# A change to a kernel

A Trainium2 kernel in raw Bass. Each change is traced through the code before it is run; then its result is given, and at the end why.

## The inputs

From the reference program:

~~~python
D_MODEL = 1024
BATCH = 1
SEQ = 512
DEPTH = 2
GRID_W = 64
D_MIX = D_MODEL
ATTN_WIDTH = D_MIX // 2
SSD_WIDTH = D_MIX - ATTN_WIDTH
HEAD_DIM = 64
N_Q_HEADS = ATTN_WIDTH // HEAD_DIM
N_KV_HEADS = 2
KV_WIDTH = N_KV_HEADS * HEAD_DIM
Q_BLOCK = 128
ROPE_THETA = 10000.0
ROPE_AXIS_DIM = HEAD_DIM // 2
SSD_HEAD_DIM = 64
SSD_HEADS = SSD_WIDTH // SSD_HEAD_DIM
SSD_GROUPS = 2
D_STATE = 128
D_CONV = 5
CONV_PAD = D_CONV // 2
CHUNK = 128
CONV_CH = SSD_WIDTH + 2 * SSD_GROUPS * D_STATE
DT_MIN = 0.001
DT_MAX = 0.1
D_IN_PROJ = ATTN_WIDTH + 2 * KV_WIDTH + SSD_WIDTH + CONV_CH + 2 * SSD_HEADS
D_FF = -(-8 * D_MODEL // (3 * 256)) * 256
EPS = 1e-6
DEPTH_2 = 1
HG_HEADS = 8
HG_HEAD_DIM = 128
HG_WIDTH = HG_HEADS * HG_HEAD_DIM
HG_CHUNK = 64
LRU_WIDTH = D_MODEL
LRU_HEADS = 8
LRU_HEAD_DIM = LRU_WIDTH // LRU_HEADS
LRU_CONV = 4
LRU_C = 8.0
CONV_WIDTH = D_MODEL
CONV_KERNEL = 31
N_BRANCH = 3
D_FF_2 = 2816
_first_inputs = second_inputs
_narrow_inputs = second_inputs
def setup_inputs(seed=0):
    out = dict(first_inputs(seed))
    for name, value in second_inputs(seed + 1).items():
        if name != "x":
            out[name + "_2"] = value
    return out
def setup_inputs(seed=0):
    import zlib
    import numpy as np
    out = dict(_drawn_inputs(seed))
    spreads = {}
    factors = {'q_norm_w': 8.0,
     'k_norm_w': 8.0,
     'cv_dw_b_2': 3.15,
     'cv_ln_g_2': 5.155,
     'cv_ln_b_2': 5.108}
    for name, (base, spread) in spreads.items():
        noise = np.random.default_rng([zlib.crc32(name.encode()), seed]).standard_normal(out[name].shape)
        drawn = base * np.exp(spread * noise) if base else spread * noise
        out[name] = __import__('jax').numpy.asarray(drawn.astype(out[name].dtype))
    for name, factor in factors.items():
        out[name] = (out[name] * factor).astype(out[name].dtype)
    return out
~~~

## The kernel

This version passes the check below. Parts that the changes do not touch are left out, as marked.

~~~python
import numpy as np
import concourse.bass as bass
from concourse import mybir
F32 = mybir.dt.float32
F32R = mybir.dt.float32r
U8 = mybir.dt.uint8
ALU = mybir.AluOpType
ACT = mybir.ActivationFunctionType
AX = mybir.AxisListType.X
P = 128
T = 512
D = 1024
DT = 8
FT = 22
NH = 8
CH = 4
RAW = 4
# ... lines 18 to 23 stand in the diff
MIX_PART = {"hf": 1024, "hq": 0, "hg": 3072, "ca": 6144, "cb": 7168}
MIX_ORDER = [(what, j + i) for j in range(0, 6, 2) for group in (("hf",), ("hq",), ("hg",), ("ca", "cb")) for i in range(2) for what in group]
MIX_ORDER += [(what, j) for group in (("hf", "hq", "hg"), ("ca", "cb")) for j in (6, 7) for what in group]
IN_ORDER = (4, 0, 10, 11, 12, 13, 14, 15, 1, 2, 3, 16, 17)
TINY = 2.0 ** -63
NORM_FFN = (1, 3, 5, 7)
ADD_FFN = (1, 3, 4, 6)
ADD_SCALE = (1.0, 1.0, 1.0, 1.0, 0.5, 1.0, 0.5)
AFTER_FFN = {2: 0, 5: 1, 6: 2, 8: 3}
AFTER_NORM = {1: 2, 3: 5, 5: 6, 7: 8}
# ... lines 34 to 42 stand in the diff
def plan():
    s = []
    def fm(name, i, c0, rows=((0, DT),)):
        for r0, nr in rows:
            s.append((name, i, r0, nr, c0, P))
    def tm(name, i, c0):
        for r0 in range(0, DT, 2):
            s.append((name, i, r0, 2, c0, 512))
    down = ((0, 8), (8, 8), (16, 6))
# ... lines 52 to 110 left out
SIGNALS = (
    "act_bsig act_bt act_ca act_cbsig act_chain act_conv0 act_cv0 act_cvout act_cvsilu act_dexp act_half act_spread "
    "act_ex act_exp act_fk act_ga act_gact act_gelu act_gln act_gm act_gsilu act_gsq act_high act_lx "
    "act_mu act_prs act_own act_pt act_qsilu act_raw act_root5 act_rooted act_silu act_sof act_square act_tanh act_v act_xb0 "
    "act_xhigh act_uhi act_xsilu act_xta act_yv act_yz act_zsilu dve_acc dve_add dve_cen dve_chain dve_conv dve_cscale "
    "dve_cu dve_da dve_dt dve_gd dve_gi dve_goff dve_gs dve_gt dve_gyb dve_hv dve_low dve_low0 act_high0 dve_mask "
# ... lines 117 to 123 stand in the diff
    "rmm": (("pe", 0.86),), "swap": (("sp", 1.8),), "kdup": (("sp", 3.0),), "xT": (("pe", 0.45),), "bT": (("pe", 0.45),), "dtT": (("pe", 0.45),),
    "vT": (("pe", 0.45),), "zT": (("pe", 0.45),), "cums": (("pe", 0.6),), "st": (("pe", 0.87),), "sc": (("pe", 0.45),),
    "run": (("pe", 0.9),), "runa": (("dve", 0.75),), "runb": (("dve", 0.75),), "dec": (("pe", 1.0),), "off": (("pe", 0.87),), "yt": (("pe", 1.75),), "ytc": (("act", 0.6),), "yb": (("pe", 0.45),), "qk": (("pe", 1.2),), "pT": (("pe", 0.45),),
    "pv": (("pe", 0.95),), "lp": (("pe", 0.65),), "near": (("pe", 0.45),), "far": (("pe", 0.9),), "ro": (("pe", 2.1),), "romm": (("pe", 0.86),),
    "gates": (("pe", 1.72),), "mean": (("pe", 0.86),), "cmm": (("pe", 0.86),), "macc": (("dve", 0.7),), "cacc": (("dve", 0.7),),
    "high": (("act", 1.04),), "uhi": (("act", 0.71),), "hhi": (("act", 0.62),), "sq": (("act", 0.61),), "root": (("act", 1.4),),
    "silu": (("act", 0.6),), "fhi": (("act", 0.62),), "zsilu": (("act", 0.65),), "conv0": (("act", 0.69),),
    "xsilu": (("act", 0.69),), "raw": (("act", 0.61),), "v": (("act", 1.0),), "rsq": (("act", 0.6),),
    "rroot": (("act", 1.35),), "xta": (("act", 0.75),), "bt": (("act", 0.61),), "ex": (("act", 0.7),),
# ... lines 133 to 139 left out
    "low": (("dve", 1.23),), "ulo": (("dve", 0.75),), "scale": (("dve", 0.75),), "hlo": (("dve", 0.7),), "acc": (("dve", 0.7),),
    "gs": (("dve", 0.7),), "mul": (("dve", 0.7),), "flo": (("dve", 0.7),), "add": (("dve", 1.5),), "xscale": (("dve", 0.75),),
    "conv": (("dve", 3.2),), "dt": (("dve", 0.5),), "rcs": (("dve", 1.5),), "rope": (("dve", 1.4),), "xtd": (("dve", 0.7),),
    "dta": (("dve", 0.3), ("act", 0.5), ("dve", 0.2), ("act", 0.3), ("dve", 1.0)), "dte": (("dve", 0.4),),
    "xd": (("dve", 0.7),), "stadd": (("dve", 1.0),), "mask": (("dve", 0.7),), "xc": (("dve", 1.4),),
    "w": (("dve", 0.7),), "ya": (("pool", 1.1),), "goff": (("dve", 1.5),), "gyb": (("dve", 1.5),), "zout": (("dve", 0.7),),
    "yz": (("act", 0.65), ("dve", 0.75)), "max": (("dve", 0.7),), "nrm": (("dve", 0.2),), "prs": (("act", 0.66),),
    "yv": (("act", 0.35), ("dve", 0.35)), "hv": (("dve", 0.75),),
    "cu": (("dve", 0.7),), "rf": (("dve", 1.1),), "tots": (("dve", 1.8),), "up": (("dve", 0.75),),
# ... lines 149 to 160 stand in the diff
}
AHEAD = 1.0
PR_OF = [i % 3 if i < 8 else (3, 4, 2, 0, 1)[(i - 8) % 5] for i in range(4 * NH)]
PR_BEFORE = {i: max(k for k in range(i) if PR_OF[k] == PR_OF[i]) for i in range(4 * NH) if PR_OF[i] in PR_OF[:i]}
TOKEN_BLOCKS = (((0, 0), (1, 0), (2, 0), (3, 0)), ((0, 1), (0, 2), (0, 3), (1, 1)),
                ((1, 2), (1, 3), (2, 1), (3, 1)), ((2, 2), (3, 2), (2, 3), (3, 3)))
class Order:
# ... lines 168 to 173 left out
        self.bank, self.after = {}, {}
        self.emptied, self.bank_end, self.held = {b: [] for b in range(8)}, [0.0] * 8, set()
# ... lines 176 to 178 left out
        self.slot_of, self.final, self.low, self.rhs, self.token = {}, {}, {}, {}, {}
        self.x = {}
        self.x_now = [("xload", j) for j in range(DT)]
        self.chains, self.filler, self.pace = [], [], 0.1
    def add(self, *step):
        group = GROUP.get(step[0], step[0])
        self.count[group] = self.n[step] = self.count.get(group, 0) + 1
        self.steps.append(step)
        t = self.now
        if FUNCTIONS.get(step[0], self.functions) != self.functions:
            self.functions = FUNCTIONS[step[0]]
            self.engine_end["act"] += 1.28
        for engine, us in TIMES.get(step[0], ()):
            t = self.engine_end[engine] = max(t, self.engine_end[engine]) + us
            if engine == "pe":
                self.now = t
            t += HANDOVER
        self.end[step] = t
        return step
    def take(self, key, ring="main"):
        self.run(lambda: any(b not in self.held for b in self.ring[ring]))
        b = min((b for b in self.ring[ring] if b not in self.held), key=lambda b: self.bank_end[b])
        self.held.add(b)
        self.bank[key], self.after[key] = b, self.emptied[b]
    def free(self, key, *evictions):
        b = self.bank[key]
        self.held.discard(b)
        self.emptied[b] = list(evictions)
        self.bank_end[b] = max(self.end[step] for _, step in evictions)
# ... lines 208 to 216 left out
    def split(self, k, high):
        yield from self.until(high)
        self.low[k] = self.add("low", k)
        self.load()
    def slot(self, name, i, r0, c0):
        k = self.next_slot
        self.next_slot += 1
        s = self.slots[k]
        assert s[:3] + (s[4],) == (name, i, r0, c0), (s, name, i, r0, c0)
        self.advance()
        self.run(lambda: k in self.low)
        return k
    def release(self):
        self.used += 1
        self.advance()
    def spawn(self, chain):
        self.chains.append([self.now, chain])
# ... lines 234 to 239 left out
    def beat(self):
        while any(c[0] <= self.now for c in self.chains):
            self.resume(min(self.chains, key=lambda c: c[0]))
            self.fill(self.now)
        self.fill(self.now)
# ... lines 245 to 268 left out
    def added(self, *steps):
        while any(s not in self.n for s in steps):
            yield 0.1
    def room(self, count=1, ring="side"):
        while sum(b not in self.held and self.bank_end[b] <= self.now for b in self.ring[ring]) < count:
            yield 0.1
# ... lines 275 to 277 left out
        for r0, nr in rows:
# ... lines 279 to 285 left out
        self.final[p] = k
# ... lines 287 to 306 left out
        for r0 in range(0, DT, 2):
# ... lines 308 to 316 left out
        self.final[p] = k
# ... lines 318 to 327 left out
    def new_x(self, m, j):
# ... lines 329 to 332 left out
        self.x["sq", m, j] = x
        self.add("sq", m, j)
        if m != 8:
            self.add("ulo", m, j)
        if j > 0 and (m, j) != (8, DT - 1):
            self.add("acc", m, j)
    def sum_ahead(self):
        yield ("acc", 8, DT - 2)
        yield from self.room()
        self.take(("sum", 8, 0), "side")
        self.add("sumx", 8)
    def mean_square(self, m):
        yield from self.until(("acc", m, DT - 1))
        count = 2 if m in (*TOKEN_NORM, 5) else 1
        if m == 5:
            yield 1.6
        yield from self.room(count)
        for t in range(count):
            self.take(("sum", m, t), "side")
        yield self.add("sum", m)
        done = self.add("root", m)
# ... lines 354 to 363 left out
        self.x_now[j] = self.add("add", a, j)
# ... lines 365 to 368 left out
    def ffn(self, f, gate, up, down, i, up0):
# ... lines 370 to 374 left out
        for j in range(FT):
# ... lines 376 to 381 left out
            self.free(("up", f, j), ("dve_mul", self.add("mul", f, j)))
            self.add("fhi", f, j)
            self.add("flo", f, j)
            if m == 5 and 4 <= j < 4 + DT:
# ... lines 386 to 393 stand in the diff
            yield from self.until(("rmm", l, t - 1))
        yield self.add("rsq", l, t)
        yield from self.room()
        self.take(("rmm", l, t), "side")
        yield self.add("rmm", l, t)
        if t > 0:
            yield from self.until(("rope", l, t - 1))
        root = self.add("rroot", l, t)
# ... lines 402 to 415 left out
    def head_chunk(self, l, i):
# ... lines 417 to 423 left out
        exp = self.add("exp", l, i)
# ... lines 425 to 466 left out
    def conv(self, l, j):
# ... lines 468 to 472 left out
        done = self.add("conv", l, j)
# ... lines 474 to 512 left out
    def ssd_states(self, l):
# ... lines 514 to 518 left out
        ex = self.add("ex", l)
# ... lines 520 to 522 left out
        for d in range(2):
            done = self.add("xd", l, 0, d)
        yield done
        for n in range(3):
            yield from self.room(2)
            for d in range(2):
                self.take(("st", l, n, d), "side")
                done = self.add("st", l, n, d)
# ... lines 531 to 534 left out
            for d in range(2):
                done = self.add("stadd", l, n, d)
# ... lines 537 to 539 left out
    def ssd_decay(self, l):
# ... lines 541 to 551 left out
        for c in range(CH):
# ... lines 553 to 558 left out
            for i in range(4):
                dexp = self.add("dexp", l, c, i)
# ... lines 561 to 641 left out
        self.ring.update(main=(4, 5, 6), side=(0, 1, 2, 3, 7))
# ... lines 643 to 656 left out
        self.ring.update(main=tuple(range(8)), side=tuple(range(8)))
# ... lines 658 to 667 left out
        self.ring.update(main=(0, 1, 2, 3), side=(4, 5, 6, 7))
# ... lines 669 to 693 left out
    def crossed(self, j):
# ... lines 695 to 719 left out
        root = self.add("roroot", j)
# ... lines 721 to 812 left out
    def center(self):
# ... lines 814 to 832 left out
        root = self.add("croot")
# ... lines 834 to 881 left out
        self.ring.update(main=(0, 1, 2, 3, 4, 5), side=(6, 7))
# ... lines 883 to 887 left out
        self.ring.update(main=(0, 1, 2, 3), side=(4, 5, 6, 7))
# ... lines 889 to 943 left out
    def whole(self):
# ... lines 945 to 955 left out
        for j in range(0, DT, 2):
# ... lines 957 to 967 left out
            for kind, i in (("sq", j - 2), ("sq", j - 1), ("acc", j - 2), ("acc", j - 1)):
                if i > 0 or i == 0 and kind == "sq":
                    self.add(kind, 0, i)
        for kind, i in (("sq", DT - 2), ("sq", DT - 1), ("acc", DT - 2), ("acc", DT - 1)):
            self.add(kind, 0, i)
        self.next_split = SPL
        for _ in range(RAW):
            self.load()
        for l in range(2):
# ... lines 977 to 988 stand in the diff
    o = Order().whole()
    n = o.n
    at, nvec = columns()
# ... lines 992 to 999 left out
    X = sb("X", 0, [DT, T])
    WR = sb("WR", 16, [RAW, SLOT])
    WHI = sb("WHI", 32, [SPL, SLOT], F32R)
    WLO = sb("WLO", 48, [SPL, SLOT], F32R)
    CON = sb("CON", 64, [7, P])
# ... lines 1005 to 1015 left out
    ACC = sb("ACC", 204, [T])
    SQF, SQ, HF = two_by_two("SQF", 74)
    RS = sb("RS", 82, [T])
    HHI = sb("HHI", 84, [DT, T], F32R)
    HLO = sb("HLO", 100, [DT, T], F32R)
    YHI = sb("YHI", 116, [DT, T], F32R)
    YLO = sb("YLO", 132, [DT, T], F32R)
    FHI = sb("FHI", 116, [FT, T], F32R)
    FLO = sb("FLO", 160, [FT, T], F32R)
# ... lines 1025 to 1029 left out
    XBC = sb("XBC", 164, [DT, T])
# ... lines 1031 to 1069 left out
    MLO = sb("MLO", 148, [DT, T], F32R)
    MHI = sb("MHI", 164, [DT, T], F32R)
    CVA = sb("CVA", 148, [2, T])
# ... lines 1073 to 1092 left out
    PS = [nc.alloc_psum_tensor(f"PS{i}", [P, 512], F32) for i in range(8)]
    IDN, ONES, BONES, TRIF, TRIB, UP, LOW = (CON[:, i, :] for i in range(7))
    def vec(name, i=0, n=1):
        return VEC[:, at[name] + i:at[name] + i + n]
    S = {name: nc.alloc_semaphore(name) for name in SIGNALS}
    s_head, s_con, s_rope, s_hb, s_out, s_spill, s_lim, s_part, s_keys = (nc.alloc_semaphore(x) for x in ("s_head", "s_con", "s_rope", "s_hb", "s_out", "s_spill", "s_lim", "s_part", "s_keys"))
# ... lines 1099 to 1106 left out
    for _, _, _, nr, _, ncol in o.slots:
        offset.append(offset[-1] + P * nr * ncol)
    def norm_weight(m, j):
        if m == 5:
            return W45[:, j:j + 1]
        return VEC[:, NORM_COLUMN[m] + j:NORM_COLUMN[m] + j + 1]
    def rooted(q, m):
        if m == 5:
            q.wait_ge(S["dve_root5"], 2)
        else:
            q.wait_ge(S["act_rooted"], n["root", m])
    def col(l, name, i=0, count=1):
        return VEC[:, at[name, l] + i:at[name, l] + i + count]
    def slot_tiles(k):
        part = slice(0 if k else 512, o.slots[k][3] * o.slots[k][5])
        return WR[:, k % RAW, part], WHI[:, k % SPL, part], WLO[:, k % SPL, part]
    def weights(k):
        size = o.slots[k][3] * o.slots[k][5]
        hi, lo = WHI[:, k % SPL, 0:size], WLO[:, k % SPL, 0:size]
        return (x.rearrange("p (r c) -> p r c", r=o.slots[k][3]) for x in (hi, lo))
# ... lines 1127 to 1143 left out
        def wait_ge(self, sem, value):
            if self.passed.get(id(sem), 0) < value:
                self.passed[id(sem)] = value
                self.engine.wait_ge(sem, value)
    def weights_split(q, k):
        q.wait_ge(S["dve_low"], n[o.low[k]])
    def emptied(q, key):
        for signal, step in o.after[key]:
            q.wait_ge(S[signal], n[step])
    def done(q, p):
        q.wait_ge(S["pe_slot"], o.final[p] + 1)
    def done_chunk(q, p, c):
        if c == CH - 1:
            q.wait_ge(S["pe_slot"], o.final[p] + 1)
        else:
            q.wait_ge(S["pe_token"], (CH - 1) * (DT // 2 * o.token[p] + DT // 2 - 1) + c + 1)
    def x_ready(q, made):
        kind, i, *j = made if made[0] != "xload" else (made[0], 0, made[1])
        if kind == "xload":
            q.wait_ge(s_x[j[0]], 16)
        elif kind == "back":
            q.wait_ge(s_back[j[0]], 16 * (i + 1))
        elif kind == "add":
            q.wait_ge(S["dve_add"], n[made])
        else:
            q.wait_ge(S["dve_xscale"], n[made])
    def tensor_engine(e):
# ... lines 1171 to 1177 left out
        q.wait_ge(S["dve_warm"], 1)
        for _ in range(3):
            e.matmul(PS[7][:, :], WARM[:, 0:P], WARM[:, :], start=True, stop=True)
        for step in o.steps:
            kind, *a = step
            if kind == "row":
                p, r = a
                k, i, nr = o.slot_of[p, r]
                out = PS[o.bank[p]][:, :]
                hi, lo = weights(k)
                first, final = r == 0, k == o.final[p] and i == nr - 1
# ... lines 1189 to 1193 left out
                if right == "H":
                    xhi, xlo = HHI[:, r, :], HLO[:, r, :]
                    q.wait_ge(S["dve_xlow"], n["hlo", of[0], r])
# ... lines 1197 to 1199 left out
                elif right == "split" and of[0] == 3:
                    xhi, xlo = MHI[:, r, :], MLO[:, r, :]
                    q.wait_ge(S["dve_xlow"], n["yls", 3, r])
                elif right == "F":
                    xhi, xlo = FHI[:, r, :], FLO[:, r, :]
                    q.wait_ge(S["dve_xlow"], n["flo", of[0], r])
                else:
# ... lines 1207 to 1211 left out
                    elif right == "heads":
                        q.wait_ge(S["dve_xlow"], n["ylo", r])
                    else:
                        q.wait_ge(S["dve_xlow"], n["yls", of[0], r])
# ... lines 1216 to 1218 left out
                if i == nr - 1:
                    t.then_inc(S["pe_slot"], 1)
                elif p[0] == "raw" and p[2] == 1 and r % 2:
                    t.then_inc(S["pe_urow"], 1)
            elif kind == "trow":
                p, r0, c = a
                k = o.slot_of[p, r0]
                hi, lo = weights(k)
# ... lines 1227 to 1229 left out
                for i in range(2):
# ... lines 1231 to 1233 left out
                    elif c == 0:
                        weights_split(q, k)
                    q.wait_ge(S["dve_ulo"], n["ulo", o.rhs[p][1], r])
                    xhi, xlo = HHI[:, r, c * P:(c + 1) * P], HLO[:, r, c * P:(c + 1) * P]
                    e.matmul(out, xhi, hi[:, i, :], start=r == 0, stop=False)
                    e.matmul(out, xhi, lo[:, i, :], start=False, stop=False)
                    t = e.matmul(out, xlo, hi[:, i, :], start=False, stop=r == DT - 1)
                t.then_inc(S["pe_slot" if c == CH - 1 else "pe_token"], 1)
            elif kind == "sumx":
# ... lines 1243 to 1253 stand in the diff
                q.wait_ge(S["dve_acc"], n["acc", m, DT - 1])
                emptied(q, ("sum", m, 0))
                if m in TOKEN_NORM:
                    emptied(q, ("sum", m, 1))
                    for c in range(CH):
                        e.matmul(PS[o.bank["sum", m, 1]][:, c:c + 1], ACC[:, c * P:(c + 1) * P], ONES[:, 0:1], start=True, stop=True)
                elif m == 5:
                    emptied(q, ("sum", m, 1))
                    e.matmul(PS[o.bank["sum", m, 1]][:, :], ONES, HF[:, 1, :], start=True, stop=True)
                e.matmul(PS[o.bank["sum", m, 0]][:, :], ONES, ACC[:, :], start=True, stop=True).then_inc(S["pe_ones"], 1)
            elif kind == "rmm":
                l, t = a
                emptied(q, step)
                q.wait_ge(S["act_square"], n["rsq", l, t])
                e.matmul(PS[o.bank[step]][:, :], BONES, SGB[:, 0, :], start=True, stop=True).then_inc(S["pe_ones"], 1)
            elif kind == "dtT" or kind == "vT":
                l, t = a[0], 0 if kind == "dtT" else 1
                q.wait_ge(S["act_raw"], n["raw", l, t])
                transposes(step, [RQ[:, t, c * P:(c + 1) * P] for c in range(CH)]).then_inc(S["pe_turn"], 1)
            elif kind == "xT":
                l, b = a
                q.wait_ge(S["act_xsilu"], n["xsilu", l, 3])
                transposes(step, [XBC[:, i, c * P:(c + 1) * P] for i, c in TOKEN_BLOCKS[b]]).then_inc(S["pe_turn"], 1)
            elif kind == "bT":
                l, h = a
                q.wait_ge(S["act_xsilu"], n["xsilu", l, 5])
                transposes(step, [XBC[:, 4 + i, (2 * h + c) * P:(2 * h + c + 1) * P] for c in range(2) for i in range(2)]
                           ).then_inc(S["pe_turn"], 1)
            elif kind == "cums":
                l, = a
                emptied(q, step)
                q.wait_ge(S["dve_da"], n["dta", l])
# ... lines 1286 to 1289 left out
            elif kind == "st":
# ... lines 1291 to 1298 left out
                t.then_inc(S["pe_st"], 1)
            elif kind == "sc":
# ... lines 1301 to 1306 left out
                t.then_inc(S["pe_sc"], 1)
            elif kind == "run":
                l, d, g = a
                emptied(q, step)
                q.wait_ge(S["dve_da"], n["dta", l])
# ... lines 1312 to 1337 left out
            elif kind == "yt":
# ... lines 1339 to 1348 left out
                t.then_inc(S["pe_yt"], 1)
# ... lines 1350 to 1417 left out
            elif kind == "ro":
# ... lines 1419 to 1425 left out
                kw = {"skip_group_check": True}
# ... lines 1427 to 1432 left out
                e.matmul(out[:, 3 * P:T], v[3], SAC[:, j % 2, 3, :], start=False, stop=True, **kw).then_inc(S["pe_ro"], 1)
            elif kind == "romm":
                emptied(q, step)
                q.wait_ge(S["act_square"], n["rosq", a[0]])
                e.matmul(PS[o.bank[step]][:, :], ONES, SQ[:, 0, :], start=True, stop=True).then_inc(S["pe_ones"], 1)
# ... lines 1438 to 1445 left out
            elif kind == "mean":
                emptied(q, step)
                q.wait_ge(S["dve_macc"], n["macc", 7])
                e.matmul(PS[o.bank[step]][:, :], ONES, LMU[:, :], start=True, stop=True).then_inc(S["pe_ones"], 1)
            elif kind == "cmm":
                emptied(q, step)
                q.wait_ge(S["dve_cacc"], n["cacc", 7])
                e.matmul(PS[o.bank[step]][:, :], ONES, HF[:, 1, :], start=True, stop=True).then_inc(S["pe_ones"], 1)
    def scalar_engine(e):
        q = Waits(e)
        own = [0]
        def settle(instruction):
            own[0] += 1
            instruction.then_inc(S["act_own"], 1)
            q.wait_ge(S["act_own"], own[0])
        def inverse_root(dst, src, count, eps, signal):
            settle(e.activation(dst, src, ACT.Ln, bias=eps, scale=1.0 / count))
            e.activation(dst, dst, ACT.Exp, scale=-0.5).then_inc(S[signal], 1)
# ... lines 1464 to 1466 left out
        for step in o.steps:
# ... lines 1468 to 1475 left out
            elif kind == "high":
                k, = a
                raw, hi, lo = slot_tiles(k)
                q.wait_ge(s_w[k % RAW], 16 * (k // RAW + 1))
                if k >= SPL:
                    q.wait_ge(S["pe_slot"], k - SPL + 1)
                e.copy(hi, raw).then_inc(S["act_high"], 1)
            elif kind == "uhi":
# ... lines 1484 to 1487 left out
                e.activation(HHI[:, j, :], X[:, j, :], ACT.Copy, scale=norm_weight(m, j)).then_inc(S["act_uhi"], 1)
            elif kind == "sq":
                m, j = a
                x_ready(q, o.x[step])
                if m in AFTER_FFN:
                    q.wait_ge(S["dve_mul"], n["mul", AFTER_FFN[m], FT - 1])
                if m == 6:
                    q.wait_ge(S["dve_xscale"], n["xscale", 4, DT - 1])
                if j >= 2 and m == 5:
                    q.wait_ge(S["dve_acc"], n["acc", m, j - 1])
                elif j >= 3:
                    q.wait_ge(S["dve_acc"], n["acc", m, j - 2])
# ... lines 1500 to 1504 left out
                e.activation(dst, X[:, j, :], ACT.Square).then_inc(S["act_square"], 1)
            elif kind == "root":
                m, = a
                q.wait_ge(s_con, 32)
                q.wait_ge(S["pe_ones"], n["sum", m])
                total = PS[o.bank["sum", m, 0]][:, :]
                if m == 5:
                    settle(e.activation(ACC[:, :], total, ACT.Ln, bias=vec("eps"), scale=1.0 / D))
                    e.activation(RS[:, :], ACC[:, :], ACT.Exp, scale=-1.0).then_inc(S["act_root5"], 1)
                    settle(e.activation(ACC[:, :], ACC[:, :], ACT.Exp, scale=-0.5))
                    q.wait_ge(S["dve_root5"], 1)
                    settle(e.activation(RS[:, :], RS[:, :], ACT.Ln, bias=vec("eps"), scale=1.0 / D))
                    e.activation(RS[:, :], RS[:, :], ACT.Exp, scale=-0.5).then_inc(S["act_rooted"], 1)
                elif m in TOKEN_NORM:
                    e.activation(RS[:, :], total, ACT.Ln, bias=vec("eps"), scale=1.0 / D)
                    settle(e.activation(RSC[:, :], PS[o.bank["sum", m, 1]][:, 0:CH], ACT.Ln, bias=vec("eps"), scale=1.0 / D))
                    e.activation(RSC[:, :], RSC[:, :], ACT.Exp, scale=-0.5)
# ... lines 1522 to 1527 stand in the diff
                if m == 6:
                    q.wait_ge(S["pe_slot"], o.slot_of[o.after[step]] + 1)
                elif j < DT - 2:
                    q.wait_ge(S["pe_urow"], 3 * (m // 2) + j // 2 + 1)
                else:
                    q.wait_ge(S["pe_slot"], o.final["raw", m // 2, 1] + 1)
                e.copy(HHI[:, j, :], HF[:, j % 2, :]).then_inc(S["act_xhigh"], 1)
            elif kind == "silu":
                f, j = a
                q.wait_ge(S["dve_gs"], n["gs", f, j])
                e.activation(SQ[:, j % 2, :], SQ[:, j % 2, :], ACT.Silu).then_inc(S["act_silu"], 1)
            elif kind == "fhi":
                f, j = a
                q.wait_ge(S["dve_mul"], n["mul", f, j])
                e.copy(FHI[:, j, :], HF[:, j % 2, :]).then_inc(S["act_xhigh"], 1)
            elif kind == "zsilu":
# ... lines 1544 to 1547 left out
                q.wait_ge(S["act_rooted"], n["root", 2 * l])
# ... lines 1549 to 1557 left out
            elif kind == "raw":
                l, t = a
                done(q, ("raw", l, t))
                if t == 4:
                    q.wait_ge(S["pe_turn"], n["dtT", l])
                elif t == 5:
                    q.wait_ge(S["pe_turn"], n["vT", l])
# ... lines 1565 to 1567 left out
            elif kind == "v":
                l, = a
                q.wait_ge(S["pe_turn"], n["vT", l])
                q.wait_ge(S["act_rooted"], n["root", 2 * l])
# ... lines 1572 to 1574 left out
            elif kind == "rsq":
                l, t = a
                q.wait_ge(S["act_raw"], n["raw", l, 2 + t])
                q.wait_ge(S["dve_xlow"], n["hlo", 2 * l, DT - 1])
                if t > 0:
                    q.wait_ge(S["pe_ones"], n["rmm", l, t - 1])
                e.activation(SGB[:, 0, :], RQ[:, (2 + t) % 4, :], ACT.Square).then_inc(S["act_square"], 1)
            elif kind == "rroot":
# ... lines 1583 to 1585 left out
                q.wait_ge(S["pe_ones"], n["rmm", l, t])
                inverse_root(RRS[:, :], PS[o.bank["rmm", l, t]][:, :], 64, vec("eps"), "act_rooted")
            elif kind == "xta":
                l, b = a
                got = PS[o.bank["xT", l, b]]
                q.wait_ge(S["pe_turn"], n["xT", l, b])
# ... lines 1592 to 1599 left out
            elif kind == "bt":
                l, h = a
                q.wait_ge(S["pe_turn"], n["bT", l, h])
# ... lines 1603 to 1614 left out
            elif kind == "dexp":
                l, c, i = a
                q.wait_ge(S["pe_dec"], n["dec", l, c])
                if c >= 2:
                    q.wait_ge(S["pe_yt"], n["yt", l, c - 2])
                e.activation(DE[:, c % 2, :, i, :], PS[o.bank["dec", l, c, i]][:, :].rearrange("p (u t) -> p u t", u=4),
                             ACT.Exp).then_inc(S["act_dexp"], 1)
            elif kind == "ytc":
                l, c = a
                q.wait_ge(S["pe_yt"], n["yt", l, c])
# ... lines 1625 to 1839 left out
            elif kind == "cvsilu":
                j, = a
                q.wait_ge(S["dve_cscale"], n["cscale", j])
                e.activation(CU[:, j, :], CU[:, j, :], ACT.Silu, bias=vec("cvn", j), scale=vec("cvg", j)).then_inc(S["act_cvsilu"], 1)
    def vector_engine(e):
        q = Waits(e)
        e.memset(WARM[:, :], 0.0).then_inc(S["dve_warm"], 1)
        own = [0]
        def settle(instruction):
            own[0] += 1
            instruction.then_inc(S["dve_own"], 1)
            q.wait_ge(S["dve_own"], own[0])
        q.wait_ge(s_head, 16)
        for step in o.steps:
# ... lines 1854 to 1857 left out
            elif kind == "low":
                k, = a
                raw, hi, lo = slot_tiles(k)
                q.wait_ge(S["act_high"], n["high", k])
                e.tensor_tensor(lo, raw, hi.bitcast(F32), ALU.subtract).then_inc(S["dve_low"], 1)
# ... lines 1863 to 1873 left out
            elif kind == "acc":
                m, j = a
                q.wait_ge(S["act_square"], n["sq", m, j])
                if j > 1:
                    q.wait_ge(S["dve_acc"], n["acc", m, j - 1])
                if m == 5:
                    e.tensor_tensor(HF[:, 1, :], HF[:, 1, :], SQ[:, 1, :], ALU.add)
                    e.tensor_tensor(ACC[:, :], ACC[:, :], SQ[:, 0, :], ALU.add).then_inc(S["dve_acc"], 1)
                else:
                    e.tensor_tensor(ACC[:, :], ACC[:, :], SQ[:, j % 2, :], ALU.add).then_inc(S["dve_acc"], 1)
            elif kind == "root" and a[0] == 5:
                q.wait_ge(S["act_root5"], 1)
                e.tensor_tensor(RS[:, :], RS[:, :], PS[o.bank["sum", 5, 1]][:, :], ALU.mult).then_inc(S["dve_root5"], 1)
                q.wait_ge(S["act_rooted"], n[step])
                e.tensor_tensor(RS[:, :], RS[:, :], ACC[:, :], ALU.mult).then_inc(S["dve_root5"], 1)
            elif kind == "scale":
                m, j = a
                q.wait_ge(S["act_rooted"], n["root", m])
                x_ready(q, o.x[step])
                if j >= 2:
                    q.wait_ge(S["dve_xlow"], n["hlo", m, j - 2])
                e.scalar_tensor_tensor(HF[:, j % 2, :], X[:, j, :], norm_weight(m, j), RS[:, :], ALU.mult, ALU.mult).then_inc(S["dve_scale"], 1)
            elif kind == "xscale":
                m, j = a
                q.wait_ge(S["act_rooted"], n["root", 5 if m == 4 else m])
# ... lines 1899 to 1902 left out
                e.scalar_tensor_tensor(X[:, j, :], X[:, j, :], norm_weight(m, j), ACC[:, :] if m == 4 else RS[:, :],
                                       ALU.mult, ALU.mult).then_inc(S["dve_xscale"], 1)
            elif kind == "hlo":
                m, j = a
                q.wait_ge(S["act_xhigh"], n["hhi", m, j])
                e.tensor_tensor(HLO[:, j, :], HF[:, j % 2, :], HHI[:, j, :].bitcast(F32), ALU.subtract).then_inc(S["dve_xlow"], 1)
            elif kind == "gs":
# ... lines 1910 to 1914 left out
                e.tensor_tensor(SQ[:, j % 2, :], PS[o.bank["gate", f, j]][:, :], RS[:, :], ALU.mult).then_inc(S["dve_gs"], 1)
            elif kind == "mul":
# ... lines 1917 to 1921 left out
                e.tensor_tensor(HF[:, j % 2, :], SQ[:, j % 2, :], PS[o.bank["up", f, j]][:, :], ALU.mult).then_inc(S["dve_mul"], 1)
            elif kind == "flo":
                f, j = a
                q.wait_ge(S["act_xhigh"], n["fhi", f, j])
                e.tensor_tensor(FLO[:, j, :], HF[:, j % 2, :], FHI[:, j, :].bitcast(F32), ALU.subtract).then_inc(S["dve_xlow"], 1)
            elif kind == "add":
                g, j = a
                done(q, ("out", g, j))
                x_ready(q, o.x[step])
                got = PS[o.bank["out", g, j]][:, :]
                if g in ADD_FFN:
                    rooted(q, NORM_FFN[ADD_FFN.index(g)])
                    if j > 0:
                        q.wait_ge(S["dve_add"], n[step] - 1)
# ... lines 1936 to 1941 stand in the diff
                settle(e.tensor_scalar(QNS[:, :], col(l, "qn", 0, 2), 0.125, None, ALU.mult))
            elif kind == "conv":
                l, j = a
                q.wait_ge(S["act_conv0"], n["conv0", l, j])
                acc, src = XBC[:, j, :], PS[o.bank["xbc", l, j]]
                for k, s in ((0, -2), (1, -1), (3, 1), (4, 2)):
                    lo, hi = max(0, -s), T - max(0, s)
                    t = e.scalar_tensor_tensor(acc[:, lo:hi], src[:, lo + s:hi + s], col(l, "cw", 8 * k + j), acc[:, lo:hi],
# ... lines 1950 to 1953 left out
            elif kind == "dt":
                l, = a
                q.wait_ge(S["pe_turn"], n["dtT", l])
                q.wait_ge(S["act_rooted"], n["root", 2 * l])
# ... lines 1958 to 1971 left out
            elif kind == "rope":
# ... lines 1973 to 1976 left out
                q.wait_ge(S["act_rooted"], n["rroot", l, t])
                e.tensor_tensor(dst, SGB[:, 2, :], RRS[:, :], ALU.mult).then_inc(S["dve_rope"], 1)
            elif kind == "xtd":
                l, b = a
                q.wait_ge(S["pe_turn"], n["xT", l, 1])
# ... lines 1982 to 2000 left out
            elif kind == "dte":
                l, = a
                q.wait_ge(S["act_ex"], n["ex", l])
# ... lines 2004 to 2006 left out
            elif kind == "xd":
# ... lines 2008 to 2011 left out
                if m > 0:
                    q.wait_ge(S["pe_st"], n["st", l, m - 1, d])
                e.tensor_tensor(by_head((XCD, XCE)[d][:, :]), by_head(XST[:, c, :]), heads_by(DTE[:, c, 8 * d:8 * d + 8]),
                                ALU.mult).then_inc(S["dve_xd"], 1)
            elif kind == "stadd":
# ... lines 2017 to 2019 left out
                q.wait_ge(S["pe_st"], n["st", l, m, d])
# ... lines 2021 to 2168 left out
                    e.tensor_tensor(qk, qk, totals(j, 1), ALU.mult).then_inc(S["dve_up"], 1)
# ... lines 2170 to 2176 left out
                    e.tensor_tensor(x, x, over, ALU.mult).then_inc(S["dve_up"], 1)
# ... lines 2178 to 2181 left out
                    e.tensor_scalar(kk[:, 0:P], kk[:, 0:P], total[:, 1:2], None, ALU.mult).then_inc(S["dve_up"], 1)
# ... lines 2183 to 2203 left out
                e.tensor_tensor(YLO[:, j, :], HF[:, 0, :], YHI[:, j, :].bitcast(F32), ALU.subtract).then_inc(S["dve_xlow"], 1)
            elif kind == "tap":
                j, s = a
                acc = CVA[:, j % 2, :]
# ... lines 2208 to 2253 left out
            elif kind == "yls":
# ... lines 2255 to 2257 left out
                lo, hi = (MLO, MHI) if x == 3 else (YLO, YHI)
                e.tensor_tensor(lo[:, j, :], src, hi[:, j, :].bitcast(F32), ALU.subtract).then_inc(S["dve_xlow"], 1)
# ... lines 2260 to 2278 left out
            elif kind == "cscale":
                j, = a
                q.wait_ge(S["act_rooted"], n["croot",])
                q.wait_ge(S["dve_cen"], n["cen", j])
                e.tensor_tensor(CU[:, j, :], CU[:, j, :], RS[:, :], ALU.mult).then_inc(S["dve_cscale"], 1)
    def gpsimd_engine(e):
        q = Waits(e)
        for step in o.steps:
            kind, *a = step
            if kind == "spill":
                for done_x in o.x[step]:
                    x_ready(q, done_x)
                e.dma_start(xkeep, X[:, :, :].rearrange("p a b -> p (a b)")).then_inc(s_spill, 16)
# ... lines 2292 to 2295 left out
            elif kind == "back":
# ... lines 2297 to 2300 left out
                elif j == 0:
                    q.wait_ge(S["dve_xlow"], n["yls", 1, 7])
                e.dma_start(X[:, j, :], xkeep[:, j * T:(j + 1) * T]).then_inc(s_back[j], 16)
            elif kind == "ya":
# ... lines 2305 to 2312 left out
                else:
                    q.wait_ge(S["pe_st"], n["st", l, 2, 1])
                e.tensor_tensor(by_head(YA[:, :]), by_head(XST[:, c, :]), heads_by(col(l, "dsk", 0, 8)), ALU.mult).then_inc(S["pool_ya"], 1)
            elif kind == "rf":
                j, = a
                if j < 2:
                    done(q, ("hf", j))
                    e.memset(SAD[:, j, :, :], 0.0)
                    e.memset(SAC[:, j, :, :], 0.0).then_inc(S["pool_sac"], 1)
    def sync_engine(e):
        q = Waits(e)
        e.dma_start(VEC[:, 0:DT], vecs[:, 0:DT]).then_inc(s_head, 16)
        for step in o.steps:
            kind, *a = step
            if kind == "xin":
                j, = a
                e.dma_start(X[:, j, :], xin[:, j, :]).then_inc(s_x[j], 16)
# ... lines 2330 to 2335 left out
            elif kind == "load":
# ... lines 2337 to 2341 left out
                part = slice(0 if k else 512, size)
                e.dma_start(WR[:, k % RAW, part], src[:, part]).then_inc(s_w[k % RAW], 16)
            elif kind == "tables":
                l, = a
                if l > 0:
                    q.wait_ge(S["pe_slot"], o.final["out", 1, 7] + 1)
# ... lines 2348 to 2363 left out
            elif kind == "vectors":
                q.wait_ge(S["pe_slot"], o.final["out", 4, 7] + 1)
                e.dma_start(HB[:, :], hbias).then_inc(s_hb, 16)
                e.dma_start(MSF[:, :, :], masks).then_inc(s_hb, 16)
            elif kind == "gwload":
                j, = a
                if j < 2:
                    q.wait_ge(S["dve_up"], n["up", 6, LAST])
# ... lines 2372 to 2381 stand in the diff
        block.tensor(tensor_engine)
        block.vector(vector_engine)
        block.scalar(scalar_engine)
        block.gpsimd(gpsimd_engine)
# ... lines 2386 to 2415 left out
    for name, i, r0, nr, c0, ncol in plan():
# ... lines 2417 to 2468 left out
~~~

## The check

Each version is built for the chip and then run in the instruction-level simulator with its race detector on. The run must end, and the outputs must be finite and agree with the reference within bounds. A version can fail by a data race, a semaphore race, a deadlock, NaN or inf, wrong values, a read of memory that it has not written, or a refusal by the build. The simulator fills memory that was never written with NaN and refuses most reads of bytes that still belong to an earlier tile.

## Change 1, to the kernel above

~~~diff
--- before.py
+++ after.py
@@ -18,6 +18,7 @@
 SPL = 4
 LOOK = 3
 SLOT = 1024
+HALVES = (slice(0, T // 2), slice(T // 2, T))
 LEVELS = (1, 2, 4, 8, 16, 32, 64)
 LAST = len(LEVELS) + 2
 TAPS = 31
@@ -34,9 +35,11 @@
 TOKEN_NORM = (0, 2, 6)
 GROUP = {
     **dict.fromkeys(["dtT", "vT", "xT", "bT", "zT", "pT"], "turn"),
-    **dict.fromkeys(["sum", "rmm", "romm", "cmm", "mean"], "ones"),
-    **dict.fromkeys(["sq", "rsq", "rosq", "csq"], "square"),
-    **dict.fromkeys(["root", "rroot", "roroot", "croot"], "rooted"),
+    **dict.fromkeys(["add", "hadd"], "add"),
+    **dict.fromkeys(["xscale", "hscale"], "xscale"),
+    **dict.fromkeys(["sum", "hsum", "rmm", "romm", "cmm", "mean"], "ones"),
+    **dict.fromkeys(["sq", "hsq", "rsq", "rosq", "csq"], "square"),
+    **dict.fromkeys(["root", "hroot", "rroot", "roroot", "croot"], "rooted"),
     **dict.fromkeys(["hlo", "flo", "ylo", "yls"], "xlow"),
     **dict.fromkeys(["hhi", "fhi", "yhi", "yhs"], "xhigh"),
 }
@@ -117,7 +120,7 @@
     "dve_macc dve_cacc dve_max dve_merge dve_mul dve_nrm dve_own dve_pick dve_runb pe_run dve_rf dve_rf0 "
     "dve_rcs dve_root5 dve_rope dve_ry dve_scale dve_stadd dve_tap dve_ulo dve_w dve_w45 dve_xbt dve_xc dve_xd dve_xlow dve_xscale "
     "dve_xtd pool_ya dve_yl dve_yv dve_yz dve_zout pe_cums pe_dec pe_gates pe_lp pe_off pe_ones pe_pv pe_qk "
-    "pe_ro pe_sc pe_slot pe_st pe_token pe_turn pe_yb pe_yt act_ytc pool_sac pe_far pe_near dve_up dve_tots dve_warm pe_urow "
+    "pe_ro pe_sc pe_half pe_slot pe_st pe_token pe_turn pe_yb pe_yt act_ytc pool_sac pe_far pe_near dve_up dve_tots dve_warm pe_urow "
 ).split()
 TIMES = {
     "row": (("pe", 0.68),), "trow": (("pe", 1.36),), "sum": (("pe", 0.9),), "sumx": (("pe", 0.86),),
@@ -149,12 +152,14 @@
     "pick": (("dve", 0.45),), "spread": (("act", 0.8),), "half": (("act", 0.8),), "ry": (("dve", 1.6),),
     "ylo": (("dve", 0.7),), "tap": (("dve", 0.75),), "xbt": (("dve", 2.5),), "ldecay": (("act", 0.7),), "lclip": (("dve", 1.1),),
     "llog": (("act", 1.4),), "ldiff": (("dve", 0.7),), "lmult": (("act", 0.65),), "lscan": (("dve", 1.95),), "yl": (("dve", 0.7),), "merge": (("dve", 1.1),),
+    "hrow": (("pe", 0.36),), "hadd": (("dve", 0.9),), "hsq": (("act", 0.45),), "hsum": (("pe", 0.5),),
+    "hroot": (("act", 1.0),), "hscale": (("dve", 0.42),),
     "yls": (("dve", 0.7),), "cen": (("dve", 0.7),), "cscale": (("dve", 0.7),),
 }
 HANDOVER = 0.2
 LOG_EXP = "natural_log_exp_and_others"
 FUNCTIONS = {
-    **dict.fromkeys("root rroot dta ex dexp gsq exp small rln dd eb roroot ldecay llog lmult croot".split(), LOG_EXP),
+    **dict.fromkeys("root hroot rroot dta ex dexp gsq exp small rln dd eb roroot ldecay llog lmult croot".split(), LOG_EXP),
     **dict.fromkeys("silu zsilu xsilu cvsilu qsilu gsilu".split(), "silu"),
     **dict.fromkeys("fk qsig gsig cbsig gact bsig".split(), "sigmoid"),
     "gelu": "gelu",
@@ -386,8 +391,40 @@
                 self.x["xscale", 4, j - 4] = self.x_now[j - 4]
                 self.x_now[j - 4] = self.add("xscale", 4, j - 4)
         for j in range(DT):
+            if (f, j) == (len(NORM_FFN) - 1, DT - 1):
+                self.last_tile(f, down, i, j)
+                continue
             self.product(("out", ADD_FFN[f], j), ("F", f), down, i, j * P, ((0, 8), (8, 8), (16, 6)))
             self.add_to_x(ADD_FFN[f], AFTER_NORM[m], j)
+    def last_tile(self, f, down, i, j):
+        p = ("out", ADD_FFN[f], j)
+        self.rhs[p] = ("F", f)
+        self.take(p)
+        for r0, nr in ((0, 8), (8, 8), (16, 6)):
+            k = self.slot(down, i, r0, j * P)
+            for r in range(nr):
+                self.slot_of[p, r0 + r] = (k, r, nr)
+                self.add("hrow", p, r0 + r, 0)
+                self.beat()
+        self.final[p] = k
+        self.spawn(self.last_half(0))
+        for r in range(FT):
+            _, i, nr = self.slot_of[p, r]
+            self.add("hrow", p, r, 1)
+            if i == nr - 1:
+                self.release()
+            self.beat()
+        self.spawn(self.last_half(1))
+    def last_half(self, h):
+        self.add("hadd", h)
+        yield self.add("hsq", h)
+        yield from self.added(("sumx", 8))
+        yield self.add("hsum", h)
+        self.add("hroot", h)
+        for j in range(DT):
+            self.add("hscale", h, j)
+            if j % 2:
+                self.add("hstore", h, j - 1)
     def rotated(self, l, t):
         self.spawn(self.turned(l, t))
         if t > 0:
@@ -977,12 +1014,6 @@
             self.block1(l)
         self.block2()
         self.run()
-        self.add("sum", 8)
-        self.free(("sum", 8, 0), ("act_rooted", self.add("root", 8)))
-        for j in range(DT):
-            self.x["xscale", 8, j] = self.x_now[j]
-            self.x["store", j] = self.x_now[j] = self.add("xscale", 8, j)
-            self.add("store", j)
         assert self.next_slot == len(self.slots)
         return self
 def build(nc, xkeep, stream, xin, vecs, consts, masks, limits, rope, hbias, gates, out):
@@ -1243,11 +1274,30 @@
                 m, = a
                 q.wait_ge(S["dve_acc"], n["acc", m, DT - 2])
                 emptied(q, ("sum", m, 0))
-                e.matmul(PS[o.bank["sum", m, 0]][:, :], ONES, ACC[:, :], start=True, stop=False)
-            elif kind == "sum" and a[0] == 8:
-                m, = a
-                q.wait_ge(S["act_square"], n["sq", m, DT - 1])
-                e.matmul(PS[o.bank["sum", m, 0]][:, :], ONES, SQ[:, (DT - 1) % 2, :], start=False, stop=True).then_inc(S["pe_ones"], 1)
+                e.matmul(PS[o.bank["sum", m, 0]][:, :], ONES, ACC[:, :], start=True, stop=False, skip_group_check=True)
+            elif kind == "hrow":
+                p, r, h = a
+                k, i, nr = o.slot_of[p, r]
+                out, part = PS[o.bank[p]], HALVES[h]
+                hi, lo = weights(k)
+                if r == 0 and h == 0:
+                    emptied(q, p)
+                if i == 0 and h == 0:
+                    weights_split(q, k)
+                q.wait_ge(S["dve_xlow"], n["flo", o.rhs[p][1], r])
+                kw = {"skip_group_check": True}
+                e.matmul(out[:, part], hi[:, i, :], FHI[:, r, part], start=r == 0 and h == 0, stop=False, **kw)
+                e.matmul(out[:, part], hi[:, i, :], FLO[:, r, part], start=False, stop=False, **kw)
+                t = e.matmul(out[:, part], lo[:, i, :], FHI[:, r, part], start=False, stop=r == FT - 1, **kw)
+                if h == 0 and r == FT - 1:
+                    t.then_inc(S["pe_half"], 1)
+                elif h == 1 and i == nr - 1:
+                    t.then_inc(S["pe_slot"], 1)
+            elif kind == "hsum":
+                h, = a
+                q.wait_ge(S["act_square"], n["hsq", h])
+                e.matmul(PS[o.bank["sum", 8, 0]][:, HALVES[h]], ONES, SQ[:, (DT - 1) % 2, HALVES[h]], start=False, stop=h == 1,
+                         skip_group_check=True).then_inc(S["pe_ones"], 1)
             elif kind == "sum":
                 m, = a
                 q.wait_ge(s_con, 32)
@@ -1522,6 +1572,16 @@
                     e.activation(RS[:, :], RS[:, :], ACT.Exp, scale=-0.5).then_inc(S["act_rooted"], 1)
                 else:
                     inverse_root(RS[:, :], total, D, vec("eps"), "act_rooted")
+            elif kind == "hsq":
+                h, = a
+                q.wait_ge(S["dve_add"], n["hadd", h])
+                q.wait_ge(S["dve_acc"], n["acc", 8, DT - 3])
+                e.activation(SQ[:, (DT - 1) % 2, HALVES[h]], X[:, DT - 1, HALVES[h]], ACT.Square).then_inc(S["act_square"], 1)
+            elif kind == "hroot":
+                h, = a
+                q.wait_ge(S["pe_ones"], n["hsum", h])
+                q.wait_ge(S["dve_xlow"], n["flo", 3, FT - 1])
+                inverse_root(HF[:, 1, HALVES[h]], PS[o.bank["sum", 8, 0]][:, HALVES[h]], D, vec("eps"), "act_rooted")
             elif kind == "hhi":
                 m, j = a
                 q.wait_ge(S["dve_scale"], n["scale", m, j])
@@ -1936,6 +1996,29 @@
                     settle(e.tensor_tensor(HF[:, 0, :], got, RS[:, :], ALU.mult))
                     got = HF[:, 0, :]
                 e.scalar_tensor_tensor(X[:, j, :], got, ADD_SCALE[g], X[:, j, :], ALU.mult, ALU.add).then_inc(S["dve_add"], 1)
+            elif kind == "hadd":
+                h, = a
+                part, p = HALVES[h], ("out", ADD_FFN[-1], DT - 1)
+                if h == 0:
+                    q.wait_ge(S["pe_half"], 1)
+                else:
+                    done(q, p)
+                x_ready(q, o.x_now[DT - 1])
+                rooted(q, NORM_FFN[-1])
+                q.wait_ge(S["dve_add"], n["add", ADD_FFN[-1], DT - 2])
+                settle(e.tensor_tensor(HF[:, 0, part], PS[o.bank[p]][:, part], RS[:, part], ALU.mult))
+                e.scalar_tensor_tensor(X[:, DT - 1, part], HF[:, 0, part], ADD_SCALE[ADD_FFN[-1]], X[:, DT - 1, part], ALU.mult,
+                                       ALU.add).then_inc(S["dve_add"], 1)
+            elif kind == "hscale":
+                h, j = a
+                part = HALVES[h]
+                q.wait_ge(S["act_rooted"], n["hroot", h])
+                if j == DT - 1:
+                    q.wait_ge(S["dve_add"], n["hadd", h])
+                else:
+                    x_ready(q, o.x_now[j])
+                e.scalar_tensor_tensor(X[:, j, part], X[:, j, part], norm_weight(8, j), HF[:, 1, part], ALU.mult,
+                                       ALU.mult).then_inc(S["dve_xscale"], 1)
             elif kind == "qns":
                 l, = a
                 q.wait_ge(s_con, 32)
@@ -2372,10 +2455,10 @@
                 else:
                     q.wait_ge(S["pe_gates"], n["gates", j - 2])
                 e.dma_start(GW[:, j % 2, :], gates[j, :, :]).then_inc(s_gw[j % 2], 16)
-            elif kind == "store":
-                j, = a
-                x_ready(q, o.x[step])
-                e.dma_start(out[:, j * T:(j + 1) * T], X[:, j, :]).then_inc(s_out, 16)
+            elif kind == "hstore":
+                h, j = a
+                q.wait_ge(S["dve_xscale"], n["hscale", h, j + 1])
+                e.dma_start(out.rearrange("p (j t) -> p j t", j=DT)[:, j:j + 2, HALVES[h]], X[:, j:j + 2, HALVES[h]]).then_inc(s_out, 16)
         q.wait_ge(s_out, 16 * DT)
     with nc.Block() as block:
         block.sync(sync_engine)
~~~

### Trace

1. The hunks, in order.
- `HALVES`: columns 0:256 and 256:512.
- `GROUP`: `hadd`, `hscale`, `hsum`, `hsq`, `hroot` join the counters of `dve_add`, `dve_xscale`, `pe_ones`, `act_square`, `act_rooted`.
- `SIGNALS`: new `pe_half`.
- `TIMES`, `FUNCTIONS`: estimates and a table name.
- `ffn`: (f=3, j=7) goes to `last_tile`, which takes one bank p = ("out", 6, 7) and issues 22 `hrow` for h=0, then 22 for h=1. `last_half` adds `hadd`, `hsq`, `hsum`, `hroot`, `hscale`, `hstore`.
- `whole`: `sum` 8, `root` 8, `xscale` 8 and `store` are removed.
- PE: `sumx` gains `skip_group_check`; `hrow` writes `PS[o.bank[p]]` by halves; `hsum` writes bank ("sum", 8, 0) by halves.
- ACT: `hsq` writes `SQ[:, 1, half]`; `hroot` writes `HF[:, 1, half]`.
- DVE: `hadd` reads bank p and writes `HF[:, 0, part]` and `X[:, 7, part]`; `hscale` scales X.
- SP: `hstore` replaces `store`.

2. Counters. Does each grouped step increment its semaphore once? `hadd` increments `dve_add`, `hscale` `dve_xscale`, `hsum` `pe_ones`, `hsq` `act_square`, and `hroot` `act_rooted` through `inverse_root`. Each counter has one incrementing engine, walking `o.steps` in list order, so `n[...]` matches. `sumx` is ungrouped and increments nothing.

3. Weight slots. `slot` is called three times, k0, k0+1, k0+2, with no `release` between. Does the third `self.run(lambda: k in self.low)` stall? `high` of slot k waits `pe_slot >= k - SPL + 1`. For k0+2 that is k0−1, reached once slot k0−2 is finished, and k0..k0+2 occupy three different positions modulo `SPL = 4`. `advance` and `load` are left out; `LOOK = 3` is consistent with three live slots but the deciding lines are not printed. In the h=1 pass `i == nr - 1` falls at r = 7, 15, 21, giving three `pe_slot` increments and three releases. The count ends at k0+3 = `o.final[p] + 1`, which `done(q, p)` waits for.

4. Accumulation in bank p. `start=r == 0 and h == 0` is true only on the first matmul, which writes 0:256. The Trainium skill, "PSUM — Partial Sum Buffer", states that such a matmul clears the written-bits of the whole 2 KiB bank on the quadrants it writes, and that a later matmul without the flag overwrites where the bit is clear. All 128 partitions are written, so h=1, r=0 overwrites 256:512 and later rows add. In the sum bank `sumx` writes all 512 columns with start, and each `hsum` adds its half of tile 7's squares. Both sums are arithmetically complete.

5. `sumx` spawn. `last_half` loops on `added(("sumx", 8))`. The place that spawns `sum_ahead` is not printed; it lies in `new_x` or `add_to_x`, left out. `sum_ahead` yields ("acc", 8, 6), which the j=6 path adds unchanged, so a trigger at j=6 would survive. The verdict does not rest on it.

6. Bank p, read against write. `hadd` for h=0 has:
`q.wait_ge(S["pe_half"], 1)` then `e.tensor_tensor(HF[:, 0, part], PS[o.bank[p]][:, part], RS[:, part], ALU.mult)`.
`pe_half` is incremented by the last matmul of h=0, r=21. The next PE instructions are the h=1 rows, `out, part = PS[o.bank[p]], HALVES[h]`, the same tensor of shape [128, 512] fp32, which is exactly one bank. Does anything keep these 66 matmuls apart from the DVE read? For h=1 `emptied` and `weights_split` are skipped (`h == 0` conditions). The only wait is `dve_xlow >= n["flo", 3, r]`, already met in the h=0 pass. On the DVE side the other waits are `x_ready(o.x_now[7])`, `rooted(q, 7)` and `dve_add >= n["add", 6, 6]`, all of which refer to work before the h=1 rows. So the read of columns 0:256 neither precedes nor follows the writes to 256:512, and both cover partitions 0 to 127, all four quadrants.

7. Could an interleaved PE step close it? `hsum` 0 waits `act_square >= n["hsq", 0]`, and `hsq` 0 waits `dve_add >= n["hadd", 0]`. Rows after `hsum` 0 in PE order are therefore ordered after the read. But `last_half(0)` adds `hadd` and `hsq` and then yields, and `spawn` only appends the chain; its first resume comes in the `beat` after `hrow` (r=0, h=1) was added. At least that row precedes `hsum` 0 on the PE queue, and by `TIMES` (0.45 + 0.2 µs for `hsq` against 0.36 µs a row) two more do. Those rows are unordered with the DVE read. The PSUM page gives the rule as guarding by bank and quadrant, not by address, and reports that a TensorE write and a VectorE read at disjoint columns of one bank collide. `skip_group_check` is named for the accumulation group and adds no wait. This is a PSUM bank conflict present on every schedule.

8. The sum bank. `hroot` 0 reads 0:256 after `pe_ones >= n["hsum", 0]`. `hsum` 1 writes 256:512 after `hsq` 1 on ACT. `hroot` 0 is added about 0.7 µs after `hsum` 0, while `last_half(1)` is spawned only after all 22 rows, about 8 µs. `hsq` 1 then follows `hroot` 0 on the ACT queue, and the `settle` on the Ln read completes it first. That chain orders the pair when the step order is as estimated.

9. SBUF accesses.
- `hsq` writes `SQ[:, 1]` after `dve_acc >= n["acc", 8, 5]`, the last reader of that slot; `sq` 8, 5 itself waited for the last `mul`.
- `hroot` writes `HF[:, 1]` after `flo` 3, 21, whose source is `HF[:, 21 % 2]`.
- `hadd` writes `HF[:, 0]` after `add` 6, 6 completes.
- `hscale` overwrites `X[:, j, half]`; the `sq` 8, j readers are covered through `hroot`, `hsum`, `sumx` and `acc` 8, 6. For j=7, `hsq` h precedes `hsum` h.
- `o.x_now[7]` is no longer updated for the last add, so it names the previous producer, which is what `hadd` needs.
- Each DVE instruction has at most one PSUM input, and all operands start at partition 0.

10. Stores. For each h, j odd gives `hstore` at 0, 2, 4, 6: eight DMAs in all, 128 on `s_out`, equal to `16 * DT`. Each waits for `hscale` h, j+1, a count above that of j. Runs are 256 fp32 contiguous, and the regions are disjoint.

11. Weighing. Counters, slots, written-bits and stores close. The fault that stands is steps 6 and 7: `hadd` 0 reads bank p while `hrow` h=1 writes the same bank and quadrants with no semaphore either way. It is structural, and comes before the sum-bank pair, which probably closes. The residual chances are a detector that compares only bytes, which would let it pass, or an unseen planning line. The forecast is a data race, reported as a PSUM bank conflict.

Verdict before the run: it fails with a data race (chance of passing: 17 in 100).

### Result

The version failed with a data race.

~~~text
PsumBankConflict: PSUM bank conflict (core 0): DVE READ(PS0) and the earlier PE WRITE(PS0) both use PSUM bank 0, partitions 0-31, and nothing orders them: the earlier instruction is PE instruction #12311 and engine DVE is only synchronized with PE instructions through #12302.
Prior Instruction I-15095 :  PE Matmult out=[dt.float32@PS0_set+256:[[512, 128], [1, 256]]] in=[dt.float32r@FHI_72_set+1280:[[11264, 128], [1, 256]], dt.float32r@WLO_52_set+3328:[[4096, 128], [1, 128]]] start_tensor_calc=False stop_tensor_calc=False tile_size=(128, 128) tile_position=(0, 0) 
Current Instruction I-19741 : DVE TensorTensor wait:S[dve_add]>=55 out=[dt.float32@SQF_66_set+512:[[2176, 128], [1, 256]]] in=[dt.float32@PS0_set:[[512, 128], [1, 256]], dt.float32@RS_67_set:[[512, 128], [1, 256]]] op=AluOpType.mult  update:S[dve_own]++1
~~~

## Trying a fix

Steps 6 and 7 found this fault. DVE I-19741 is `hadd` 0 reading `PS0` columns 0:256. PE I-15095, #12311, is an h=1 `hrow` writing from `PS0_set+256`. DVE has synchronized with PE only through #12302, so same-bank halves need an order or separate banks; separate banks keep the overlap.

~~~diff
--- before.py
+++ after.py
@@ -408,4 +408,5 @@
                 self.beat()
         self.final[p] = k
+        self.take((*p, 1))
         self.spawn(self.last_half(0))
         for r in range(FT):
@@ -1279,13 +1280,14 @@
                 p, r, h = a
                 k, i, nr = o.slot_of[p, r]
-                out, part = PS[o.bank[p]], HALVES[h]
+                key = (*p, 1) if h else p
+                out, part = PS[o.bank[key]], HALVES[h]
                 hi, lo = weights(k)
-                if r == 0 and h == 0:
-                    emptied(q, p)
+                if r == 0:
+                    emptied(q, key)
                 if i == 0 and h == 0:
                     weights_split(q, k)
                 q.wait_ge(S["dve_xlow"], n["flo", o.rhs[p][1], r])
                 kw = {"skip_group_check": True}
-                e.matmul(out[:, part], hi[:, i, :], FHI[:, r, part], start=r == 0 and h == 0, stop=False, **kw)
+                e.matmul(out[:, part], hi[:, i, :], FHI[:, r, part], start=r == 0, stop=False, **kw)
                 e.matmul(out[:, part], hi[:, i, :], FLO[:, r, part], start=False, stop=False, **kw)
                 t = e.matmul(out[:, part], lo[:, i, :], FHI[:, r, part], start=False, stop=r == FT - 1, **kw)
@@ -2007,5 +2009,6 @@
                 rooted(q, NORM_FFN[-1])
                 q.wait_ge(S["dve_add"], n["add", ADD_FFN[-1], DT - 2])
-                settle(e.tensor_tensor(HF[:, 0, part], PS[o.bank[p]][:, part], RS[:, part], ALU.mult))
+                key = (*p, 1) if h else p
+                settle(e.tensor_tensor(HF[:, 0, part], PS[o.bank[key]][:, part], RS[:, part], ALU.mult))
                 e.scalar_tensor_tensor(X[:, DT - 1, part], HF[:, 0, part], ADD_SCALE[ADD_FFN[-1]], X[:, DT - 1, part], ALU.mult,
                                        ALU.add).then_inc(S["dve_add"], 1)
~~~

While the first bank stays held, `take` gives the second half another one, `emptied` orders its first write after the previous evictions, and its own start clears that bank's written-bits. `hadd` 1 reads the same key. The added hold needs one more free bank, likely available after the first pass. The sum bank, whose order goes through `hroot` 0 and `hsq` 1 on ACT, is the main place where a hidden second conflict could show. Chance of passing: 85 in 100.

The patched version passed the check.

The run confirms that separate banks cure this fault with the overlap kept: the h=1 rows write another bank while `hadd` 0 reads the first. The cost is a second bank, taken and not given back, and a possible wait in `emptied` at h=1. That a bank would be free rested on left-out lines. The shared sum bank passed unchanged, in this step order only; separate banks there would drop that dependence. The patched version was not run on a chip.

## Why change 1 failed

The deciding rule stands in the message and in the Trainium skill, "PSUM — Partial Sum Buffer": two engines must be ordered per bank and 32-partition quadrant, even at disjoint columns. In the original kernel `add` read only after `done(q, ("out", g, j))`, which covers every write to the bank.

By that page a chip is harmed when the two overlap: `PSUM_COLLISION`, status 1004, mostly wrong reads (not run).

The trace in hindsight. The forecast was right, and steps 6 and 7 decided it. The message shows at least three unordered rows (r = 0, 1, 2).

The message settles step 11's doubt: the detector compares banks, not bytes. Step 3 (`advance`, `load`) and step 5 (the spawn of `sum_ahead`) rested on left-out lines; the patched version, which leaves those lines alone, ran to the end. Step 8 rested on estimated step order; the patched version keeps that shared bank and passed, so the order held in the schedule that was run. Of step 4, the sum bank's single `start` across both halves is kept and gave right values. The single `start` across both halves of bank p is gone, so its values were not tested.

To carry over. When one matmul output is split into column halves so that another engine reads the first half while TensorE still writes the second, check that the halves lie in different PSUM banks or that a semaphore orders the read against every later write. Disjoint columns of one bank and quadrant do not separate them.
